# A change to a kernel

A Trainium2 kernel in Tile. Each change is traced through the code before it is run; then its result is given, and at the end why.

## The inputs

From the reference program:

~~~python
D_MODEL = 2048
BATCH = 1
SEQ = 256
DEPTH = 1
DEC_BATCH = 8
DEC_SEQ = 4
PAST_LEN = 2048
PAGE_SIZE = 128
A_WIDTH = D_MODEL // 2
N_HEADS_A = 4
DV_A = A_WIDTH // N_HEADS_A
DK_A = DV_A // 2
B_WIDTH = D_MODEL - A_WIDTH
DK_B = 128
N_HEADS_B = B_WIDTH // DK_B
DV_B = B_WIDTH // N_HEADS_B
D_FF = 5504
CONV_W = 3
CHUNK = 64
EPS = 1e-5
ALPHA = (2 * DEPTH) ** 0.25
BETA = (8 * DEPTH) ** -0.25
PROJ_SIZES = (N_HEADS_A * DK_A, N_HEADS_A * DK_A, A_WIDTH, N_HEADS_A, N_HEADS_A, A_WIDTH,
              N_HEADS_B * DK_B, N_HEADS_B * DK_B, B_WIDTH, B_WIDTH)
D_IN = sum(PROJ_SIZES)
kernel_name = 'hymba_mlstm_hgrn2_convffn_deepnorm_adaln_step'
_first_inputs = setup_inputs
_narrow_inputs = setup_inputs
~~~

The reference program's inputs, by name, type and shape:

~~~text
x_prompt: float32 [1, 256, 2048]
x_sample: float32 [8, 4, 2048]
state_mlstm_C: float32 [1, 8, 4, 128, 256]
state_mlstm_n: float32 [1, 8, 4, 128]
state_mlstm_m: float32 [1, 8, 4]
state_hgrn_S: float32 [1, 8, 8, 128, 128]
cache_ffn_conv: float32 [1, 8, 2, 5504]
c_prompt: float32 [1, 2048]
c_sample: float32 [8, 2048]
hgrn_lb_logits: float32 [2, 1024]
w_ada: float32 [1, 2048, 12288]
b_ada: float32 [1, 12288]
w_in: float32 [1, 2048, 7176]
b_gate_a: float32 [1, 2, 4]
norm_a: float32 [1, 1024]
norm_b: float32 [1, 1024]
w_out: float32 [1, 2048, 2048]
ln1_g: float32 [1, 2048]
ln1_b: float32 [1, 2048]
w_up: float32 [1, 2048, 11008]
conv_w: float32 [1, 3, 5504]
conv_b: float32 [1, 5504]
w_down: float32 [1, 5504, 2048]
ln2_g: float32 [1, 2048]
ln2_b: float32 [1, 2048]
~~~

## The kernel

This version passes the check below. Parts that the changes do not touch are left out, as marked.

~~~python
from contextlib import ExitStack
import numpy as np
import concourse.bacc as bacc
import concourse.bass as bass
import concourse.tile as tile
from concourse import mybir
from concourse.bass_utils import run_bass_kernel_spmd
F32 = mybir.dt.float32
F32R = mybir.dt.float32r
U8 = mybir.dt.uint8
AF = mybir.ActivationFunctionType
ALU = mybir.AluOpType
PSUM = bass.MemoryType.PSUM
P = 128
D = 2048
KT = 16
TP = 256
NB = 8
TS = 4
T = TP + NB * TS
SP0 = T - P
HA, HB = 4, 8
DVA = 256
DFF = 5504
NF = DFF // P
EPS = 1e-5
ALPHA = 2.0 ** 0.25
BIG = 3.0e38
GK = 8
NT = 72
NL = 3
NH = 4
NR = 4
NA = 3
NPRE = 9
STAGE = ()
LOPOOL = ()
AD0 = 168
UNITS = (3, 3, 0, 3)
WIDTH = 3
SPACING = 5
KG = (2, 2, 4, 4, 4)
ADA_K = (2, 2, 4, 4, 4)
NSPLIT = 28
NUP = 3
LEVELS = (1, 2, 4, 8, 16, 32, 64)
CHUNKS = (15, 14, 14)
PK = {}
_o = 0
for _n, _w in (("b_ada", 96), ("norm_a", 8), ("norm_b", 8), ("ln1_g", 16), ("ln1_b", 16), ("ln2_g", 16),
               ("ln2_b", 16), ("conv_w", 3 * NF), ("conv_b", NF), ("lb", 16)):
    PK[_n] = (_o, _o + _w)
    _o += _w
NPK = _o
CC = {}
TW = 96
_o = 0
for _n, _w in (("ident", P), ("i4", 32), ("bm3", NB), ("cap", 416), ("dmask", T)):
    CC[_n] = (_o, _o + _w)
    _o += _w
NCC = _o
def _constants():
    c = np.zeros((P, NCC), np.float32)
    def put(name, a):
        c[: a.shape[0], CC[name][0]:CC[name][1]] = a
    p = np.arange(P)
    put("ident", np.eye(P, dtype=np.float32))
    t = np.arange(TP)
    tok = SP0 + p
    ts = TP + np.arange(NB * TS)
    same = (tok[:, None] >= TP) & ((tok[:, None] - TP) // TS == (ts[None, :] - TP) // TS)
    ok = np.concatenate([p[:, None] <= t[None, :], p[:, None] <= p[None, :],
                         same & (tok[:, None] <= ts[None, :])], 1)
    put("cap", np.where(ok, BIG, -BIG).astype(np.float32))
    put("dmask", np.concatenate([np.eye(P), np.eye(P), tok[:, None] == ts[None, :]], 1).astype(np.float32))
    put("bm3", ((p[:, None] % 32) // TS == np.arange(NB)[None, :]).astype(np.float32))
    put("i4", np.tile(np.eye(32, dtype=np.float32), (4, 1)))
    first = np.zeros(T, bool)
    first[TP::TS] = True
    rows = np.zeros((HA, 2, T), np.float32)
    rows[:, 0] = np.where(first, 0.0, 1.0)
    rows[:, 1] = np.where(first, -BIG, 0.0)
    lm = np.zeros((P, len(LEVELS), T // 2), np.float32)
    for i, m in enumerate(LEVELS):
        def pair(s, u):
            return (s // (2 * m) == u // (2 * m)) & (s % (2 * m) < m)
        r = p[p % (2 * m) >= m]
        lm[:, i, :P] = np.tile(pair(p[:, None], r[None, :]), (1, 2))
        if m < TS:
            r = ts[ts % (2 * m) >= m]
            lm[:, i, P:] = (tok[:, None] >= TP) & pair(tok[:, None], r[None, :])
    return c, lm.reshape(P, -1), rows
WIN_ORDER = []
for _g in range(4):
    WIN_ORDER += [("a", _g), ("b", 2 * _g), ("b", 2 * _g + 1)]
Y_ORDER = [k for kind, h in WIN_ORDER for k in ((2 * h, 2 * h + 1) if kind == "a" else (8 + h,))]
O_QA, O_KA, O_VA, O_IA, O_FA, O_OA, O_FB, O_QB, O_VB, O_GB = (
    0, 512, 1024, 2048, 2052, 2056, 3080, 4104, 5128, 6152)
def head_cols(kind, h):
    if kind == "a":
        return [O_QA + h * P, O_KA + h * P, O_VA + h * DVA, O_VA + h * DVA + P, O_OA + h * DVA, O_OA + h * DVA + P]
    return [O_FB + h * P, O_QB + h * P, O_VB + h * P, O_GB + h * P]
def _ada_units():
    u, k = [], 0
    for n in ADA_K:
        u.append([16 * m + k + q for m in range(2) for q in range(n)])
        k += n
    return u + [[16 * m + 8 * z + q for q in range(8)] for m in range(2, 6) for z in range(2)]
UNITS_ADA = _ada_units()
STEPS_ADA = [(u, g) for u, f in enumerate(UNITS_ADA) for g in range(2 * len(f))]
class K:
    def __init__(self, ctx, tc, i, o):
        self.ctx, self.tc, self.nc, self.i, self.o = ctx, tc, tc.nc, i, o
        self.n = 0
    def nm(self, s):
        self.n += 1
        return f"{s}_{self.n}"
    def tt(self, out, a, b, op, eng=None):
        (eng or self.nc.vector).tensor_tensor(out=out, in0=a, in1=b, op=op)
    def stt(self, out, a, s, b, op0, op1):
        self.nc.vector.scalar_tensor_tensor(out=out, in0=a, scalar=s, in1=b, op0=op0, op1=op1)
    def tsc(self, out, a, s1, s2, op0, op1=None, eng=None):
        kw = {} if op1 is None else {"op1": op1}
        (eng or self.nc.vector).tensor_scalar(out=out, in0=a, scalar1=s1, scalar2=s2, op0=op0, **kw)
    def act(self, out, a, f, **kw):
        self.nc.scalar.activation(out, a, f, **kw)
    def mm(self, out, lhsT, rhs, start, stop, **kw):
        self.nc.tensor.matmul(out, lhsT, rhs, start=start, stop=stop, **kw)
    def ps(self, w, tag="sd"):
        return self.psum.tile([P, w], F32, tag=tag, name=self.nm(tag), bufs={"mm": 2, "ad": 1, "sd": 5}[tag])
    def t288(self, dt=F32):
        return self.misc.tile([P, T], dt, tag="t", name=self.nm("t"), bufs=NT)
    def pk(self, name, j, n=1):
        a = PK[name][0] + j
        return self.pks[:, a:a + n]
    def cst(self, name, rows=P):
        a, b = CC[name]
        return self.cs[:rows, a:b]
    def split(self, src, hi=None, lo=None):
        hi = self.t288(F32R) if hi is None else hi
        lo = self.t288(F32R) if lo is None else lo
        self.nc.scalar.copy(hi, src)
        self.tt(lo, src, hi.bitcast(F32), ALU.subtract)
        return hi, lo
    def queue_weights(self):
        i, q = self.i, []
        for g, ks in enumerate(KG):
            if g == len(KG) - 1:
                q.append(i["w_gate"])
            q += [i[f"w_in_a{g}"][p] for p in range(NSPLIT * ks // GK)]
        for n in range(56 - NSPLIT):
            q += [i["w_in_b"][n][:, z * GK:(z + 1) * GK] for z in range(2)]
        q += [i["w_out_a"][n] for n in range(KT)]
        q += [i["w_out_b"][z, p] for z in range(2) for p in range(KT // 2)]
        q += [i["w_up_a"][g, p] for g in range(4) for p in range(NUP)]
        j = 0
        for c, nk in enumerate(CHUNKS):
            for n in range(2 * max(j, NUP), 2 * (j + nk)):
                q += [i["w_up_b"][n - 2 * NUP][:, z * GK:(z + 1) * GK] for z in range(2)]
            j += nk
            for n in range(KT):
                q += [i[f"w_down{c}"][n][:, :GK], i[f"w_down{c}"][n][:, GK:]]
        self.wq = q
        self.w_raw, self.w_hi, self.w_lo, self.w_used = [], [], [], 0
    def load_to(self, n):
        while len(self.w_raw) < min(n, len(self.wq)):
            src = self.wq[len(self.w_raw)]
            raw = self.wp.tile([P, 1024], F32, tag="raw", name=self.nm("raw"), bufs=NR)
            w = int(np.prod(src.shape[1:]))
            self.nc.sync.dma_start(raw[:, :w], src.rearrange("p a c -> p (a c)") if len(src.shape) == 3
                                   else src.rearrange("p a b c -> p (a b c)"))
            self.w_raw.append((raw, w))
    def high_to(self, n):
        while len(self.w_hi) < min(n, len(self.wq)):
            self.load_to(len(self.w_hi) + 1)
            raw, w = self.w_raw[len(self.w_hi)]
            hi = self.wp.tile([P, 1024], F32R, tag="whi", name=self.nm("whi"), bufs=NH)
            self.nc.scalar.copy(hi[:, :w], raw[:, :w])
            self.w_hi.append(hi)
    def low_to(self, n):
        while len(self.w_lo) < min(n, len(self.wq)):
            self.high_to(len(self.w_lo) + 1)
            (raw, w), hi = self.w_raw[len(self.w_lo)], self.w_hi[len(self.w_lo)]
            lo = self.wp.tile([P, 1024], F32R, tag="wlo", name=self.nm("wlo"), bufs=NL)
            self.tt(lo[:, :w], raw[:, :w], hi[:, :w].bitcast(F32), ALU.subtract)
            self.w_lo.append(lo)
    def granule(self):
        n = self.w_used
        self.w_used += 1
        self.low_to(n + NL - 1)
        self.high_to(n + NH - 1)
        self.load_to(n + NL + NR - 1)
        return self.w_hi[n], self.w_lo[n]
    def products(self, ps, hl, c0, xs, first, last, w=P):
        hi, lo = hl
        for q, (xh, xl) in enumerate(xs):
            c = slice(c0 + q * w, c0 + (q + 1) * w)
            self.mm(ps, hi[:, c], xh, first and q == 0, False)
            self.mm(ps, hi[:, c], xl, False, False)
            self.mm(ps, lo[:, c], xh, False, last and q == len(xs) - 1)
    def project(self, xs):
        ps = self.ps(T, "mm")
        for k in range(0, len(xs), GK):
            part = xs[k:k + GK]
            self.products(ps, self.granule(), 0, part, k == 0, k + GK >= len(xs))
            self.slot()
        return ps
    def tick(self):
        for g in list(self.bg):
            if next(g, self) is self:
                self.bg.remove(g)
    def slot(self):
        self.tick()
        self.credit += self.rate
        while self.credit >= 1.0:
            self.credit -= 1.0
            self.ada_step()
        self.since += 1
        for g in list(self.active):
            if next(g, self) is self:
                self.active.remove(g)
    def later(self, *fs):
        def run():
            for f in fs:
                f()
                yield
        self.bg.append(run())
    def settle(self):
        while self.bg:
            self.tick()
    def ada_load(self, n):
        while len(self.ad_raw) < min(n, len(STEPS_ADA)):
            s = len(self.ad_raw)
            ahead = 0 <= s - AD0 < NPRE
            if not ahead and s >= (self.ad_n if s < AD0 else max(self.ad_n, AD0 + NPRE)) + NA:
                break
            if ahead:
                raw = self.pre.tile([P, 1024], F32, tag="apre", name=self.nm("apre"), bufs=NPRE)
            else:
                raw = self.wp.tile([P, 1024], F32, tag="araw", name=self.nm("araw"), bufs=NA)
            self.nc.sync.dma_start(raw, self.i["w_ada"][s])
            self.ad_raw.append(raw)
    def ada_step(self):
        s = self.ad_n
        if s >= self.ad_stop:
            return
        self.ad_n += 1
        self.ada_load(s + NA)
        raw, (u, g) = self.ad_raw[s], STEPS_ADA[s]
        w = 32 * len(UNITS_ADA[u])
        nk = 256 // w
        if g == 0:
            if self.ad_pend is not None and self.ad_pend[0]:
                next(self.ad_pend[1])
            self.ad_ps = self.ps(w, self.ad_tag if u % 2 else "ad")
        for z in range(nk):
            k = nk * g + z
            for q in range(4):
                c = (4 * z + q) * w
                self.mm(self.ad_ps[32 * q:32 * q + 32], self.csp[:, k, :], raw[:, c:c + w], k == 0, k == KT - 1)
        if k == KT - 1:
            self.ad_pend = [True, None]
            self.ad_pend[1] = self.ada_finish(u, self.ad_ps, self.ad_pend)
            self.bg.append(self.ad_pend[1])
    def ada_finish(self, u, ps, pend):
        f = UNITS_ADA[u]
        n = len(f)
        tr = self.misc.tile([P, 256], F32, tag="adsb", name=self.nm("adsb"), bufs=2)[:, :32 * n]
        self.nc.vector.transpose(out=tr, in_=ps)
        pend[0] = False
        tr = tr.rearrange("p (q r) -> p q r", r=32)[:, :, 0:9]
        while f:
            j, which = f[0], f[0] // KT
            m = sum(1 for x in f if x // KT == which)
            self.stt(self.mod[:, j:j + m, :], tr[:, :m], 1.0 if which in (1, 4) else 0.0,
                     self.pk("b_ada", j, m).unsqueeze(2).to_broadcast([P, m, 9]), ALU.add, ALU.add)
            f, tr = f[m:], tr[:, m:]
            if which == 1:
                for k in range(j - KT, j - KT + m):
                    self.bg.append(self.hidden(k))
        yield
    def mp(self, which, n):
        return self.mod[:, 16 * which + n, 0:1]
    def ms(self, which, n):
        return self.mod[:, 16 * which + n, 1:9].unsqueeze(2).to_broadcast([P, NB, TS])
    @staticmethod
    def smp(ap):
        return ap[:, TP:T].rearrange("p (b t) -> p b t", t=TS)
# ... lines 289 to 303 left out
    def colsum(self, ps, t, k, n):
        j = 32 * (k % 4)
        self.mm(ps[j:j + 32], self.ones[:, :32], t, k < 4, k >= n - 4)
    def total(self, ps):
        sb = self.t288()
        self.nc.scalar.copy(sb, ps)
        out = self.ps(T)
        self.mm(out, self.ones, sb, True, True)
        return out
    def log1pexp(self, src):
        e = self.t288()
        self.act(e, src, AF.Abs)
        self.act(e, e, AF.Exp, scale=-1.0)
        self.act(e, e, AF.Ln, bias=1.0)
        return e
    def run(self):
        nc, tc, ctx, i = self.nc, self.tc, self.ctx, self.i
        self.misc = ctx.enter_context(tc.tile_pool(name="misc", bufs=1))
        self.wp = ctx.enter_context(tc.tile_pool(name="wp", bufs=1))
        self.psum = ctx.enter_context(tc.tile_pool(name="psum", bufs=1, space=PSUM))
# ... lines 324 to 336 left out
        self.ad_raw, self.ad_n, self.ad_pend, self.h = [], 0, None, []
        self.ad_stop, self.ad_tag = AD0 - 4, "sd"
        self.start()
        self.mixer()
        self.tail()
    def start(self):
# ... lines 343 to 346 left out
        for k in range(KT):
            nc.sync.dma_start(xs[k], i["xt"][:, k, :])
        self.ada_load(NA)
        a, b = CC["cap"][0], PK["b_ada"][1]
        nc.sync.dma_start(self.cs[:, :a], i["cst"][:, :a])
# ... lines 352 to 382 left out
        self.z = [self.t288() for _ in range(NSPLIT)]
        self.load_to(2)
        for _ in range(2):
            self.tick()
# ... lines 387 to 405 left out
    def partial(self, a, ps, first):
        if first:
            self.nc.scalar.copy(a, ps)
        else:
            self.tt(a, a, ps, ALU.add)
        yield
    def hidden(self, k):
        x = self.xs[k]
        hf = self.t288()
        self.tt(x, x, self.rx, ALU.mult)
        self.tsc(hf[:, :TP], x[:, :TP], self.mp(1, k), self.mp(0, k), ALU.mult, ALU.add)
        self.tt(self.smp(hf), self.smp(x), self.ms(1, k), ALU.mult)
        self.tt(self.smp(hf), self.smp(hf), self.ms(0, k), ALU.add)
        yield
        self.h.append(self.split(hf))
    def mixer(self):
        nc, i = self.nc, self.i
        self.y = [None] * KT
        with self.tc.tile_pool(name="side", bufs=1) as side:
            self.side = side
            self.qm = []
            for j in range(2):
                t = side.tile([P, NB, 32], F32, name=f"qm{j}")
# ... lines 429 to 434 left out
            lmf = side.tile([P, len(LEVELS), T // 2], F32, tag="km", name="lmf", bufs=1)
            nc.sync.dma_start(lmf, i["lm"].rearrange("p (a b) -> p a b", b=T // 2))
            nc.gpsimd.tensor_copy(self.lm, lmf)
            self.hgrn_lb()
            self.ad_tag = "ad"
            hl = self.granule()
            ps = self.ps(T, "mm")
# ... lines 442 to 447 left out
            def ready(t):
                have.append(t)
                kh, n = pend[0]
                if len(have) == n:
                    todo.append((self.mlstm if kh[0] == "a" else self.hgrn, kh[1], list(have)))
                    have.clear()
                    pend.pop(0)
            def feed():
                if todo and g not in self.active and len(self.active) < WIDTH and self.since >= SPACING:
                    f, h, zs = todo.pop(0)
                    self.active.append(f(h, zs))
                    self.since = 0
# ... lines 460 to 462 left out
                    ps = self.ps(T, "mm")
# ... lines 464 to 470 left out
            def fed():
                feed()
                slot()
# ... lines 474 to 490 left out
                    ps = self.ps(T, "mm")
# ... lines 492 to 499 left out
    def hgrn_lb(self):
        side = self.side
        self.lb = side.tile([P, HB], F32, name="lb")
        self.lb1 = side.tile([P, HB], F32, name="lb1")
        m = side.tile([P, HB], F32, name="lbm")
        e = side.tile([P, 2 * HB], F32, name="lbe")
# ... lines 506 to 509 left out
        self.tt(m, e[:, :HB], e[:, HB:], ALU.add)
        self.nc.vector.reciprocal(m, m)
        self.tt(self.lb, e[:, :HB], m, ALU.mult)
        self.tsc(self.lb1, self.lb, -1.0, 1.0, ALU.mult, ALU.add)
    def gates(self, ps):
        nc, i, side = self.nc, self.i, self.side
        H = HA
        row = lambda: self.t288()[:H]
        bg = side.tile([64, 1], F32, name="bg")
        nc.gpsimd.dma_start(bg, i["bg"])
        m0 = side.tile([H, NB], F32, name="m0")
# ... lines 521 to 524 left out
        rp = side.tile([P, T + 72], F32, name="rp")
        self.rp = rp
        nc.gpsimd.memset(rp, 0.0)
        self.em = side.tile([P, T], F32, name="em")
        nc.gpsimd.memset(self.em, 0.0)
# ... lines 530 to 543 left out
        b, g, gm, M = row(), row(), row(), row()
        nc.vector.tensor_tensor_scan(out=b, data0=rmul, data1=xf, initial=0.0, op0=ALU.mult, op1=ALU.add)
        yield
        self.tt(g, logi, b, ALU.subtract)
        nc.vector.tensor_copy(gm, g)
        self.tt(self.smp(gm)[:, :, 0], self.smp(g)[:, :, 0], m0, ALU.max)
        nc.vector.tensor_tensor_scan(out=M, data0=radd, data1=gm, initial=0.0, op0=ALU.add, op1=ALU.max)
        yield
        r4 = rp[:H]
        self.tsc(r4[:, :T], M, -1.0, None, ALU.mult)
        bc = lambda ap: ap.unsqueeze(2).to_broadcast([H, NB, TS])
# ... lines 555 to 565 left out
        mo = side.tile([H, 1 + NB], F32, name="mo")
        nc.vector.tensor_copy(mo[:, 0:1], mt[:, TP - 1:TP])
        nc.vector.tensor_copy(mo[:, 1:], self.smp(mt)[:, :, TS - 1])
        nc.gpsimd.dma_start(self.o["m"], mo)
        yield
        nc.vector.tensor_copy(r4[:, T + 40:T + 72], wk[:, TP:T])
        tp = self.ps(5 * H)
        for q, t0 in enumerate((0, P, SP0)):
# ... lines 574 to 577 left out
        self.gt = side.tile([P, 5, H], F32, name="gt")
        nc.vector.tensor_copy(self.gt, tp.rearrange("p (a b) -> p a b", b=H))
    def to_token_major(self, src, bank):
        for q, t0 in enumerate((0, P, SP0)):
            self.nc.tensor.transpose(bank[:, q * P:(q + 1) * P], src[:, t0:t0 + P], self.cst("ident"))
    def diagonal(self):
        qm = self.qm[self.nq % len(self.qm)]
        self.nq += 1
        qd = qm.rearrange("p b t -> p (b t)")
        return qm, bass.AP(tensor=qd.tensor, offset=qd.offset, ap=[qd.ap[0], [32 + TS, NB], [1, TS]])
    def carried(self, qm, st, w):
        cp = self.ps(w)
        for b in range(NB):
            j = 32 * (b % 4)
            self.mm(cp[j:j + 32], qm[:, b, :], st[:, b, :], b < 4, b >= 4)
        return cp
    def triple(self):
        return self.side.tile([P, 3, 32], F32, tag="tri", name=self.nm("tri"), bufs=5)
    @staticmethod
    def x3(ap):
        return ap.unsqueeze(1).to_broadcast([P, 3, 32])
    def stack(self, out, src):
        self.nc.tensor.transpose(out[:96], src.rearrange("p a b -> p (a b)"), self.cst("ident"))
    def stacked(self, tp, part):
        t = self.side.tile([96, P], F32R, tag="stk", name=self.nm("stk"), bufs=6)
        self.nc.scalar.copy(t, tp[:96])
        r = slice(32 * part, 32 * part + 32)
        self.tt(t[r], tp[r], t[r].bitcast(F32), ALU.subtract)
        return t
    def masked(self, t):
        vm = self.side.tile([96, NB, P], F32R, tag="km", name=self.nm("vm"), bufs=1)
        self.tt(vm, t.bitcast(F32).unsqueeze(1).to_broadcast([96, NB, P]),
                self.cst("bm3", 96).unsqueeze(2).to_broadcast([96, NB, P]), ALU.mult, eng=self.nc.gpsimd)
        return vm
    def outer(self, k3, vm, x):
        u = self.ps(512)
        self.mm(u, k3, vm[:, 4 * x:4 * x + 4, :], True, True)
        return u
    def update(self, st, decay, u, x):
        for b in range(4 * x, 4 * x + 4):
            self.stt(st(b), st(b), decay(b), u[:, (b % 4) * P:(b % 4 + 1) * P], ALU.mult, ALU.add)
    def mlstm(self, h, z):
        nc, side = self.nc, self.side
        q, k, v0, v1, o0, o1 = z
        SC = float(P) ** -0.5
        c0 = side.tile([P, NB, DVA + 1], F32, tag="c0", name=self.nm("c0"), bufs=1)
        nc.sync.dma_start(c0, self.i["c0"][h])
        vs = side.tile([P, 3, DVA + 1], F32, tag="vsa", name=self.nm("vs"), bufs=1)
# ... lines 626 to 633 left out
        bc = self.ps(T + 72)
        self.mm(bc, sel, self.rp, True, True)
        vt = self.ps(512)
        self.to_token_major(v0, vt)
        self.stack(vt[:, 384:], vr[0])
        yield
        dm = side.tile([P, 416], F32, tag="s416", name=self.nm("dm"), bufs=4)
# ... lines 641 to 645 left out
        sc = side.tile([P, NB], F32, tag="sc", name=self.nm("sc"), bufs=2)
        nc.vector.tensor_copy(sc, bc[:, T + 32:T + 40])
        ks = self.triple()
        self.tt(ks, self.x3(k[:, TP:T]), self.x3(bc[:, T + 40:T + 72]), ALU.mult)
# ... lines 650 to 660 left out
        kw = side.tile([P, 2, P], F32, tag="kw", name=self.nm("kw"), bufs=2)
# ... lines 662 to 671 left out
        ci = side.tile([P, DVA + 1], F32, tag="cia", name=self.nm("ci"), bufs=1)
# ... lines 673 to 683 left out
        def attend(lhs, lci):
            o = self.ps(T)
            self.mm(o[:, 0:TP], lhs(0), s[:, 0:TP], True, False)
            self.mm(o[:, P:TP], lhs(1), s[:, TP:384], False, False)
            self.mm(o[:, TP:T], lhs(2), s[:, 384:416], False, False)
            self.mm(o[:, TP:T], lci, self.cst("i4"), False, True)
            return o
        den = attend(lambda a: self.ones, ci[:, DVA:DVA + 1].to_broadcast([P, P]))
        yield
        co = side.tile([P, DVA + 1], F32, tag="co", name=self.nm("co"), bufs=1)
# ... lines 694 to 705 left out
        self.tt(rd, rd, eb, ALU.max)
        nc.vector.reciprocal(rd, rd)
        ce = lambda e: lambda b: c0[:, b, e * P:(e + 1) * P]
        dc = lambda b: sc[:, b:b + 1]
# ... lines 710 to 728 left out
        self.tsc(var, ss, 1.0 / DVA, EPS, ALU.mult, ALU.add)
        rs = self.rstd_of(var, pool=True)
        na = side.tile([P, 2 * NB], F32, tag="na", name=self.nm("na"), bufs=2)
        nc.vector.tensor_reduce(out=na[:, :NB], in_=ks[:, 0, :].rearrange("p (b t) -> p b t", t=TS),
                                axis=mybir.AxisListType.X, op=ALU.add)
        self.tt(na[:, NB:], c0[:, :, DVA], sc, ALU.mult)
# ... lines 735 to 739 left out
        for e in range(2):
            y = self.t288()
            self.stt(y, hs[e], self.pk("norm_a", 2 * h + e), rs, ALU.mult, ALU.mult)
            self.tt(y, y, lse[e], ALU.mult)
            ys.append(y)
# ... lines 745 to 750 left out
    def hgrn(self, h, z):
# ... lines 752 to 766 left out
        def v4(ap, m):
            w = T if m < TS else TP
            return ap[:, :w].rearrange("p (n z m) -> p n z m", z=2, m=m)
        xs = {}
        def decays(m):
            x = xs[m] = self.t288()
            c4, x4 = v4(c, m), v4(x, m)
            self.act(x4[:, :, 1, :], c4[:, :, 1, :], AF.Exp)
            if m == 1:
                nc.gpsimd.tensor_copy(x4[:, :, 0, :], v4(k, m)[:, :, 0, :])
            else:
                end = c4[:, :, 0, m - 1:m].to_broadcast(list(c4[:, :, 0, :].shape))
                self.tt(x4[:, :, 0, :], end, c4[:, :, 0, :], ALU.subtract)
                self.act(x4[:, :, 0, :], x4[:, :, 0, :], AF.Exp)
        def weigh(m):
            x4, c4 = v4(xs[m], m), v4(c, m)
            end = c4[:, :, 0, m - 1:m].to_broadcast(list(c4[:, :, 0, :].shape))
            self.tt(c4[:, :, 1, :], c4[:, :, 1, :], end, ALU.add)
            self.tt(x4[:, :, 1, :], x4[:, :, 1, :], v4(q, m)[:, :, 1, :], ALU.mult)
            if m > 1:
                self.tt(x4[:, :, 0, :], x4[:, :, 0, :], v4(k, m)[:, :, 0, :], ALU.mult, eng=nc.gpsimd)
# ... lines 788 to 802 left out
        def select(m, p):
            as3 = lambda ap: ap.rearrange("p (n m) -> p n m", m=m)
            w = (T if m < TS else TP) // 2
            nc.vector.copy_predicated(v4(a, m)[:, :, 1, :], as3(self.lm[:, LEVELS.index(m), :w]), as3(p))
        vs = side.tile([P, 3, P], F32, tag="vs", name=self.nm("vs"), bufs=WIDTH)
        nc.scalar.copy(vs, vt[:, :384].rearrange("p (a b) -> p a b", b=P))
# ... lines 809 to 812 left out
        a = side.tile([P, 416], F32, tag="s416", name=self.nm("a"), bufs=4)
# ... lines 814 to 823 left out
        eb = side.tile([P, 2, NB, TS], F32, tag="eb", name=self.nm("eb"), bufs=WIDTH)
# ... lines 825 to 827 left out
        s0 = side.tile([P, NB, P], F32, tag="s0", name=self.nm("s0"), bufs=2)
# ... lines 829 to 849 left out
        ci = side.tile([P, P], F32, tag="ci", name=self.nm("ci"), bufs=WIDTH)
# ... lines 851 to 892 left out
        kwt = side.tile([P, 2, P], F32, tag="kw", name=self.nm("kwt"), bufs=2)
# ... lines 894 to 902 left out
        of, sq = self.t288(), self.t288()
# ... lines 904 to 909 left out
        so = side.tile([P, P], F32, tag="so", name=self.nm("so"), bufs=1)
# ... lines 911 to 916 left out
        self.tsc(var, ss, 1.0 / P, EPS, ALU.mult, ALU.add)
        rs = self.rstd_of(var, pool=True)
        yield
        yield
        y = self.t288()
        self.stt(y, of, self.pk("norm_b", h), rs, ALU.mult, ALU.mult)
        self.tt(y, y, lg, ALU.mult)
        self.y[8 + h] = self.split(y)
    def gated(self, r, src, which, n):
        self.stt(r[:, :TP], src[:, :TP], self.mp(which, n), r[:, :TP], ALU.mult, ALU.add)
        t = self.side_t()
        self.tt(t, self.smp(src), self.ms(which, n), ALU.mult)
        self.tt(self.smp(r), self.smp(r), t, ALU.add)
    def side_t(self):
        return self.misc.tile([P, NB, TS], F32, tag="gt", name=self.nm("gt"), bufs=3)
    def moments(self, ws, wq, st):
# ... lines 933 to 950 left out
        while done < KT:
# ... lines 952 to 957 left out
            while k < min(centred, st["ready"]) and len(squared) < 2:
# ... lines 959 to 961 left out
                k += 1
            for eng in (nc.vector, nc.gpsimd):
                if centred < KT:
                    self.tt(r[centred], r[centred], piv, ALU.subtract, eng=eng)
                    centred += 1
            yield
    def closing(self, n, ps, which, st):
        self.gated(self.r[n], ps, which, n)
        yield
        st["ready"] = n + 1
    def tiny(self):
        return self.misc.tile([TW, T // TW], F32, tag="tiny", name=self.nm("tiny"), bufs=24)
    def by_token(self, *pairs):
        n = sum(w.shape[1] for _, w in pairs)
        p = self.ps(T // TW * n)[:TW].rearrange("p (j w) -> p j w", w=n)
        o = 0
        for src, w in pairs:
            k = w.shape[1]
            for j in range(T // TW):
                self.mm(p[:, j, o:o + k], src[:, TW * j:TW * j + TW], w, True, True)
            o += k
        return [p[:, :, q] for q in range(n)]
    def spread(self, v):
        p = self.ps(T)
        for j in range(T // TW):
            self.mm(p[:, TW * j:TW * j + TW], v[:, j:j + 1].to_broadcast([TW, P]), self.cst("ident", TW)[:, :TW], True, True)
        return p
    def kept(self, p, copy=None):
        t = self.t288()
        (copy or self.nc.scalar.copy)(t, p)
        return t
    def rsqrt(self, v, eps, between=None):
        r, q, o = self.tiny(), self.tiny(), self.tiny()
        self.act(r, v, AF.Ln, bias=eps[:TW])
        self.act(r, r, AF.Exp, scale=-0.5)
        if between:
            between()
        self.stt(q, v, eps[:TW], r, ALU.add, ALU.mult)
        self.stt(q, q, -0.5, r, ALU.mult, ALU.mult)
        self.stt(o, q, 1.5, r, ALU.add, ALU.mult)
        return o
    def deviation(self, a1, a2):
        d, v, w = self.tiny(), self.tiny(), self.tiny()
        self.tsc(d, a1, 1.0 / D, None, ALU.mult)
        self.tt(w, d, d, ALU.mult)
        self.stt(v, a2, 1.0 / D, w, ALU.mult, ALU.subtract)
        return d, v
    def constants(self):
        nc, one = self.nc, self.misc.tile
        X = mybir.AxisListType.X
        g, b = self.pk("ln1_g", 0, KT), self.pk("ln1_b", 0, KT)
        self.bm, self.ba = one([P, KT], F32, name="bm"), one([P, KT], F32, name="ba")
        self.k4, self.kd = one([P, 4], F32, name="k4"), one([P, 4], F32, name="kd")
        self.ws = [self.t288()[:, :256].rearrange("p (k c) -> p k c", c=32) for _ in range(2)]
        self.wsq = [self.t288()[:, :256].rearrange("p (k c) -> p k c", c=32) for _ in range(2)]
        for t in self.ws + self.wsq:
            nc.gpsimd.memset(t, 0.0)
            nc.gpsimd.memset(t[:, :, 0:1], 1.0)
        nc.vector.tensor_reduce(out=self.kd[:, 0:1], in_=b, axis=X, op=ALU.add)
        bp = self.ps(1)
        self.mm(bp, self.ones, self.kd[:, 0:1], True, True)
        yield
        self.tsc(self.kd[:, 1:2], bp, 1.0 / D, None, ALU.mult)
        self.tsc(self.bm, b, self.kd[:, 1:2], None, ALU.subtract)
        self.tsc(self.ba, b, ALPHA, None, ALU.mult)
        for z in range(2):
            gz, bz = g[:, z * 8:z * 8 + 8], self.bm[:, z * 8:z * 8 + 8]
            w, q = self.ws[z], self.wsq[z]
            nc.vector.tensor_copy(w[:, :, 1], gz)
            self.tt(q[:, :, 1], gz, gz, ALU.mult)
            self.stt(w[:, :, 2], gz, 2.0, gz, ALU.mult, ALU.mult)
            self.stt(w[:, :, 3], gz, 2.0, bz, ALU.mult, ALU.mult)
        t = self.t288()[:, :4 * KT].rearrange("p (a k) -> p a k", k=KT)
        nc.vector.tensor_copy(t[:, 0], g)
        self.tt(t[:, 1], g, g, ALU.mult)
        self.stt(t[:, 2], g, 2.0, self.bm, ALU.mult, ALU.mult)
        self.tt(t[:, 3], self.bm, self.bm, ALU.mult)
        nc.vector.tensor_reduce(out=self.kd, in_=t, axis=X, op=ALU.add)
        kp = self.ps(4)
        self.mm(kp, self.ones, self.kd, True, True)
        yield
        self.tsc(self.kd, kp, -1.0 / D, None, ALU.mult)
        i4 = self.cst("i4")
        nc.vector.tensor_copy(self.k4[:, 0:1], i4[:, 0:1])
        for w, c in ((1, 0), (2, 1), (3, 2)):
            self.stt(self.k4[:, w:w + 1], i4[:, 0:1], self.kd[:, c:c + 1], i4[:, w:w + 1], ALU.mult, ALU.add)
        self.tsc(self.kd[:, 3:4], kp[:, 3:4], 1.0 / D, EPS, ALU.mult, ALU.add)
    def norms(self):
        nc, r = self.nc, self.r
        s1, s2 = self.sums
        c1, c2 = self.t288(), self.t288()
        nc.scalar.copy(c1, s1)
        nc.vector.tensor_copy(c2, s2)
        self.low_to(self.w_used + NUP)
        a1, a3, a5, a6, a2, a4 = self.by_token((c1, self.k4), (c2, self.cst("i4")[:, :2]))
        def unit(n):
            self.tick()
            for _ in range(n):
                self.ada_step()
        self.ad_tag = "mm"
        unit(UNITS[0])
        d, v = self.deviation(a1, a2)
        dp = self.spread(d)
        e4 = self.tiny()
        def f0(k):
            self.tt(r[k], r[k], db, ALU.subtract, eng=nc.gpsimd)
        def f1(k):
            self.stt(r[k], r[k], self.pk("ln1_g", k), r1b, ALU.mult, ALU.mult)
        def between():
            self.tt(e4, a5, d, ALU.mult)
            self.tt(e4, a4, e4, ALU.subtract)
        r1 = self.rsqrt(v, self.eps, between)
        db = self.kept(dp)
        for k in range(3):
            f0(k)
        unit(UNITS[1])
        r1p = self.spread(r1)
        m2, q = self.tiny(), self.tiny()
        self.stt(m2, a3, 1.0 / D, r1, ALU.mult, ALU.mult)
        self.tt(e4, e4, r1, ALU.mult)
        self.tt(q, m2, m2, ALU.mult)
        self.tt(e4, e4, a6, ALU.add)
        self.tt(e4, e4, r1, ALU.mult)
        self.stt(q, e4, 1.0 / D, q, ALU.mult, ALU.subtract)
        m2p = self.spread(m2)
        r2 = self.rsqrt(q, self.kd[:, 3:4])
        r1b = self.kept(r1p)
        unit(UNITS[2])
        r2p = self.spread(r2)
        m2b = self.kept(m2p)
        for k in range(2):
            f1(k)
        r2b = self.kept(r2p)
        unit(UNITS[3])
        self.ad_tag = "ad"
        h2, ts, hf, hs = self.h2, {}, {}, {}
        def f2(k):
            t = ts[k] = self.t288()
            self.stt(t, r[k], self.bm[:, k:k + 1], m2b, ALU.add, ALU.subtract)
            self.tt(t, t, r2b, ALU.mult)
        def f3(k):
            t = ts.pop(k)
            h = hf[k] = self.t288()
            self.act(h[:, :TP], t[:, :TP], AF.Identity, scale=self.mp(4, k), bias=self.mp(3, k))
            u = self.side_t()
            self.tt(u, self.smp(t), self.ms(4, k), ALU.mult, eng=nc.gpsimd)
            self.tt(self.smp(h), u, self.ms(3, k), ALU.add, eng=nc.gpsimd)
        def f4(k):
            hi = hs[k] = self.t288(F32R)
            nc.scalar.copy(hi, hf[k])
        def f5(k):
            hi, lo = hs.pop(k), self.t288(F32R)
            self.tt(lo, hf.pop(k), hi.bitcast(F32), ALU.subtract, eng=nc.gpsimd if k in LOPOOL else None)
            h2.append((hi, lo))
        def f6(k):
            self.act(r[k], r[k], AF.Identity, scale=ALPHA, bias=self.ba[:, k:k + 1])
        ups = [self.ps(T, "sd" if n % 2 or n > 2 else "mm") for n in range(2 * NUP)]
        base = self.w_used
        todo = [(0, z, p) for z in range(2) for p in range(NUP)] + [(g, 2, p) for g in range(1, 4) for p in range(NUP)]
        def product():
            g, z, p = todo.pop(0)
            if z == 2:
                hl, k, nk = self.granule(), 4 * g, 4
            else:
                n = base + p
                hl, k, nk = (self.w_hi[n], self.w_lo[n]), 2 * z, 2
                self.w_used += z
            for j in range(2):
                self.products(ups[2 * p + j], hl, j * 512 + k % 4 * P, h2[k:k + nk], k == 0, k + nk == KT)
        for s in range(KT + 10):
            for f, k in ((f2, s), (f4, s - 1), (f3, s), (f5, s - 1), (f1, s + 2), (f6, s - 1), (f0, s + 3)):
                if 0 <= k < KT:
                    f(k)
            if s in STAGE:
                self.low_to(base + NUP + 1 + STAGE.index(s))
            for _ in range(3 if todo and todo[0][0] == 0 else 1):
                if todo and len(h2) >= 4 * todo[0][0] + (4 if todo[0][1] else 2):
                    product()
            self.tick()
        assert not todo
        return ups
    def tail(self):
        nc, i, r = self.nc, self.i, self.r
        with self.tc.tile_pool(name="pre", bufs=1) as self.pre:
            self.ad_stop = 8 * 24
            st = {"ready": 0}
            pad = lambda ws: lambda n: ws[n // 8][:, n % 8, :]
            self.bg.append(self.moments(pad(self.ws), pad(self.wsq), st))
            for p in range(KT // 2):
                hl = self.granule()
                for j in range(2):
                    ps = self.ps(T, "mm")
                    self.products(ps, hl, j * 512, [self.y[k] for k in Y_ORDER[12:]], True, True)
                    self.tick()
                    self.bg.append(self.closing(2 * p + j, ps, 2, st))
                while self.ad_n < min(AD0, AD0 - 4 + 2 * p):
                    self.ada_step()
                self.ada_load(AD0 + min(NPRE + NA, 2 * p))
            self.low_to(self.w_used + NL - 1)
            self.settle()
            self.sums = st["sums"]
            self.h2 = h2 = []
            ups = self.norms()
        with self.tc.tile_pool(name="fin", bufs=1) as fin:
            self.rate = 0.5
            cache = fin.tile([P, NF, NB, 2], F32, name="cache")
            nc.gpsimd.dma_start(cache, i["cache"])
            co = fin.tile([P, NF, 18], F32, name="convo")
            W = TP + 6 * NB
            exts = []
            for j in range(3):
                e = fin.tile([P, W + 2], F32, name=f"ext{j}")
                nc.gpsimd.memset(e[:, 0:2], 0.0)
                exts.append(e)
            def convolve(j, pa, cv, wait=0):
                for _ in range(wait):
                    yield
                ext = exts[j % 3]
                se = ext[:, 2 + TP:].rearrange("p (b t) -> p b t", t=6)
                nc.gpsimd.tensor_copy(se[:, :, 0:2], cache[:, j])
                nc.scalar.copy(ext[:, 2:2 + TP], pa[:, :TP])
                nc.vector.tensor_copy(se[:, :, 2:6], self.smp(pa))
                yield
                self.tsc(cv, ext[:, 0:W], self.pk("conv_w", j), self.pk("conv_b", j), ALU.mult, ALU.add)
                self.stt(cv, ext[:, 1:1 + W], self.pk("conv_w", NF + j), cv, ALU.mult, ALU.add)
                self.stt(cv, ext[:, 2:2 + W], self.pk("conv_w", 2 * NF + j), cv, ALU.mult, ALU.add)
                nc.gpsimd.tensor_copy(co[:, j, 0:2], ext[:, TP:TP + 2])
                nc.gpsimd.tensor_copy(co[:, j, 2:18].rearrange("p (b t) -> p b t", t=2), se[:, :, 4:6])
                yield
                self.act(cv, cv, AF.Gelu)
            def gate(j, cv, pu, ff, wait=0):
                for _ in range(wait):
                    yield
                f = self.t288()
                self.tt(f[:, :TP], cv[:, :TP], pu[:, :TP], ALU.mult)
                cs = bass.AP(tensor=cv.tensor, offset=cv.offset + TP + 2, ap=[cv.ap[0], [6, NB], [1, TS]])
                self.tt(self.smp(f), cs, self.smp(pu), ALU.mult)
                yield
                ff[j] = (self.split(f, *(fin.tile([P, T], F32R, tag="ff", name=self.nm("ff"), bufs=31) for _ in range(2))))
            j0 = 0
            for ci, nk in enumerate(CHUNKS):
                ff = [None] * nk
                for j in range(j0, j0 + nk):
                    cv = fin.tile([P, W], F32, tag="cv", name=self.nm("cv"), bufs=3)
                    if j < NUP:
                        self.bg.append(convolve(j, ups[2 * j], cv, j))
                        self.bg.append(gate(j, cv, ups[2 * j + 1], ff, j + 3))
                        if j == 0:
                            self.tick()
                        continue
                    pa = self.project(h2)
                    self.bg.append(convolve(j, pa, cv))
                    pu = self.project(h2)
                    self.bg.append(gate(j - j0, cv, pu, ff))
                last = ci == len(CHUNKS) - 1
                if ci == 0:
                    while self.ad_n < 8 * 24:
                        self.ada_step()
                if last:
                    st = {"ready": 0}
                    one = lambda n: self.ones[:, :32]
                    self.bg.append(self.moments(one, one, st))
                for n in range(KT):
                    ps = self.ps(T, "mm")
                    self.products(ps, self.granule(), 0, ff[:GK], True, False)
                    self.slot()
                    if n == 0:
                        while None in ff:
                            self.tick()
                        if last:
                            nc.scalar.preload_act_table_set("natural_log_exp_and_others")
                    self.products(ps, self.granule(), 0, ff[GK:], False, True)
                    self.slot()
                    if last:
                        self.bg.append(self.closing(n, ps, 5, st))
                    else:
                        self.later(lambda n=n, ps=ps: self.gated(r[n], ps, 5, n))
                j0 += nk
            self.settle()
            nc.gpsimd.dma_start(self.o["conv"], co)
            c1, c2 = self.t288(), self.t288()
            nc.scalar.copy(c1, st["sums"][0])
            nc.vector.tensor_copy(c2, st["sums"][1])
            one = self.cst("i4")[:, :1]
            d, v = self.deviation(*self.by_token((c1, one), (c2, one)))
            rt = self.rsqrt(v, self.eps)
            rs = self.kept(self.spread(rt))
            self.tt(d, d, rt, ALU.mult)
            d = self.kept(self.spread(d), nc.vector.tensor_copy)
            eng = [nc.gpsimd if k % 3 == 2 else nc.vector for k in range(KT)]
            def scale(k):
                self.tt(r[k], r[k], rs, ALU.mult, eng=eng[k])
            for k in range(3):
                scale(k)
            for k in range(KT):
                self.tt(r[k], r[k], d, ALU.subtract, eng=eng[k])
                if k + 3 < KT:
                    scale(k + 3)
                g, b = self.pk("ln2_g", k), self.pk("ln2_b", k)
                if k > 10 and k % 2:
                    self.tsc(r[k], r[k], g, b, ALU.mult, ALU.add)
                else:
                    self.act(r[k], r[k], AF.Identity, scale=g, bias=b)
                nc.sync.dma_start(self.o["y"][:, k, :], r[k])
def _tiles(w, ncol):
    k = w.shape[0] // P
    return np.ascontiguousarray(w.reshape(k, P, ncol, P).transpose(2, 1, 0, 3))
def _features(a):
    a = np.asarray(a)
    f = a.shape[-1]
    a = a.reshape(a.shape[:-1] + (f // P, P))
    n = a.ndim
    return np.ascontiguousarray(a.transpose((n - 1, n - 2) + tuple(range(n - 2))))
def prepare(inp):
    g = {k: np.asarray(v) for k, v in inp.items()}
    arr = {}
    x = np.concatenate([g["x_prompt"].reshape(TP, D), g["x_sample"].reshape(NB * TS, D)], 0)
    arr["xt"] = _features(x)
    arr["ct"] = _features(np.concatenate([g["c_prompt"], g["c_sample"]], 0))
    w_ada = g["w_ada"][0].reshape(KT, P, 6 * KT, 4, 32)
    steps = []
    for f in UNITS_ADA:
        w = w_ada[:, :, f].transpose(1, 0, 3, 2, 4).reshape(P, -1, 1024)
        steps += [w[:, n] for n in range(w.shape[1])]
    arr["w_ada"] = np.ascontiguousarray(np.stack(steps))
    w_in = g["w_in"][0]
    cols = np.concatenate([np.arange(c, c + P) for kh in WIN_ORDER for c in head_cols(*kh)])
    wt = _tiles(w_in[:, cols], 56)
    k0 = 0
    for n, ks in enumerate(KG):
        nj = GK // ks
        arr[f"w_in_a{n}"] = np.ascontiguousarray(
            wt[:NSPLIT, :, k0:k0 + ks].reshape(NSPLIT // nj, nj, P, ks, P).transpose(0, 2, 1, 3, 4))
        k0 += ks
    arr["w_in_b"] = np.ascontiguousarray(wt[NSPLIT:])
    wg = np.zeros((D, 64), np.float32)
    wg[:, 0:HA] = w_in[:, O_IA:O_IA + HA]
    wg[:, 32:32 + HA] = w_in[:, O_FA:O_FA + HA]
    arr["w_gate"] = np.ascontiguousarray(wg.reshape(KT, P, 64).transpose(1, 0, 2))
    bg = np.zeros((64, 1), np.float32)
    bg[0:HA, 0] = g["b_gate_a"][0, 0]
    bg[32:32 + HA, 0] = g["b_gate_a"][0, 1]
    arr["bg"] = bg
    arr["m0"] = np.ascontiguousarray(g["state_mlstm_m"][0].T)
    wo = _tiles(g["w_out"][0].reshape(KT, P, D)[Y_ORDER].reshape(D, D), KT)
    arr["w_out_a"] = np.ascontiguousarray(wo[:, :, :GK])
    arr["w_out_b"] = np.ascontiguousarray(
        wo[:, :, GK:].reshape(KT // 2, 2, P, 2, 4, P).transpose(3, 0, 2, 1, 4, 5))
    wu = _tiles(g["w_up"][0], 2 * NF)
    wu = wu.reshape(2, NF, P, KT, P).transpose(1, 0, 2, 3, 4).reshape(2 * NF, P, KT, P)
    arr["w_up_a"] = np.ascontiguousarray(
        wu[:2 * NUP].reshape(NUP, 2, P, 4, 4, P).transpose(3, 0, 2, 1, 4, 5))
    arr["w_up_b"] = np.ascontiguousarray(wu[2 * NUP:])
    k0 = 0
    for c, nk in enumerate(CHUNKS):
        arr[f"w_down{c}"] = _tiles(g["w_down"][0][k0 * P:(k0 + nk) * P], KT)
        k0 += nk
    c0 = np.concatenate([g["state_mlstm_C"][0], g["state_mlstm_n"][0][..., None]], -1)
    arr["c0"] = np.ascontiguousarray(c0.transpose(1, 2, 0, 3))
    arr["s0"] = np.ascontiguousarray(g["state_hgrn_S"][0].transpose(1, 2, 0, 3))
    arr["cache"] = _features(g["cache_ffn_conv"][0])
    parts = {
        "norm_a": _features(g["norm_a"][0]), "norm_b": _features(g["norm_b"][0]),
        "ln1_g": _features(g["ln1_g"][0]), "ln1_b": _features(g["ln1_b"][0]),
        "ln2_g": _features(g["ln2_g"][0]), "ln2_b": _features(g["ln2_b"][0]),
        "b_ada": _features(g["b_ada"][0]),
        "conv_w": _features(g["conv_w"][0]).transpose(0, 2, 1).reshape(P, 3 * NF),
        "conv_b": _features(g["conv_b"][0]),
        "lb": _features(g["hgrn_lb_logits"]).transpose(0, 2, 1).reshape(P, 2 * HB),
    }
    pk = np.zeros((P, NPK), np.float32)
    for k, (a, b) in PK.items():
        pk[:, a:b] = parts[k]
    arr["pk"] = pk
    arr["cst"], arr["lm"], arr["rows"] = _constants()
    return arr
OUTS = {
    "y": (P, KT, T), "m": (HA, 1 + NB), "cp": (HA, P, DVA + 1), "cs": (HA, P, NB, DVA + 1),
    "sp": (HB, P, P), "ss": (HB, P, NB, P), "conv": (P, NF, 18),
}
def build(arr):
    nc = bacc.Bacc("TRN2", target_bir_lowering=False, num_devices=1)
    i = {k: nc.dram_tensor(k, v.shape, mybir.dt.from_np(v.dtype), kind="ExternalInput").ap() for k, v in arr.items()}
    o = {k: nc.dram_tensor("o_" + k, s, F32, kind="ExternalOutput").ap() for k, s in OUTS.items()}
    with tile.TileContext(nc) as tc:
        with tc.manual_schedule(), ExitStack() as ctx:
            K(ctx, tc, i, o).run()
    return nc
# ... lines 1350 to 1362 left out
def kernel(**inputs):
    arr = prepare(inputs)
    nc = build(arr)
    r = run_bass_kernel_spmd(nc, [arr], core_ids=[0])
    return finish({k: r.results[0]["o_" + k] for k in OUTS})
~~~

## The check

Each version is built for the chip and then run in the instruction-level simulator with its race detector on. The run must end, and the outputs must be finite and agree with the reference within bounds. A version can fail by a data race, a semaphore race, a deadlock, NaN or inf, wrong values, a read of memory that it has not written, or a refusal by the build. The simulator fills memory that was never written with NaN and refuses most reads of bytes that still belong to an earlier tile. Tile gives a tile its slot at its first write; tiles of one tag take their slots in the order in which the code first writes them, while other ready work may be reordered; a deadlock over slots is found when the kernel is built.

## Change 1, to the kernel above

~~~diff
--- before.py
+++ after.py
@@ -40,7 +40,7 @@
 WIDTH = 3
 SPACING = 5
 KG = (2, 2, 4, 4, 4)
-ADA_K = (2, 2, 4, 4, 4)
+ADA_K = (2, 2, 2, 2, 4, 4)
 NSPLIT = 28
 NUP = 3
 LEVELS = (1, 2, 4, 8, 16, 32, 64)
@@ -1245,9 +1245,10 @@
             one = self.cst("i4")[:, :1]
             d, v = self.deviation(*self.by_token((c1, one), (c2, one)))
             rt = self.rsqrt(v, self.eps)
-            rs = self.kept(self.spread(rt))
+            rp = self.spread(rt)
             self.tt(d, d, rt, ALU.mult)
-            d = self.kept(self.spread(d), nc.vector.tensor_copy)
+            dp = self.spread(d)
+            rs, d = self.kept(rp), self.kept(dp)
             eng = [nc.gpsimd if k % 3 == 2 else nc.vector for k in range(KT)]
             def scale(k):
                 self.tt(r[k], r[k], rs, ALU.mult, eng=eng[k])
~~~

### Trace

1. Hunks in order.
 - Hunk 1: `ADA_K` goes from (2,2,4,4,4) to (2,2,2,2,4,4). It feeds `_ada_units`, `UNITS_ADA`, `STEPS_ADA`, the host packing of `w_ada`, the width `w` of `ad_ps`, and the parity test `self.ad_tag if u % 2 else "ad"`, so it can touch PSUM tags "ad", "sd" and "mm".
 - Hunk 2: in the closing norm, the two `spread` results `rp` and `dp` (tag "sd") are both made before either copy. The copy of `dp` moves from VectorE to the default `nc.scalar.copy`.

2. Unit sizes. Before: 4,4,8,8,8 and then eight of 8, which is 13 units. After: 4,4,4,4,8,8 and then eight of 8, which is 14 units. Steps are `2 * len(f)`: 8+8+16+16+16 = 64 before and 8·4+16·2 = 64 after, plus 128, so 192 = `8 * 24` both times. `AD0` = 168 and the stops keep their step numbers.

3. Is a four-feature unit still well formed? `w` = 128 and `nk` = 2, so one step reads 2·4·128 = 1024 columns and eight steps reach k = 15. `prepare` reshapes with the same `UNITS_ADA`. In `ada_finish`, `tr` is 128 wide and n = 4, with features k, k+1, 16+k, 16+k+1. The `while f` loop takes m = 2 twice, and `hidden` is appended for the right two k. Shapes and data agree.

4. The parity is different. The eight later units were numbers 5..12 and are now 6..13. Steps 160..175 were unit 11 and are now unit 12; steps 176..191 were unit 12 (even, always "ad") and are now unit 13 (odd, whatever `ad_tag` holds). Question: what does `ad_tag` hold at step 176?

5. Value of `ad_n`. Before the tail, `ad_stop` is `AD0 - 4` = 164. In the tail, `while self.ad_n < min(AD0, AD0 - 4 + 2 * p)` runs it to 164 at p=0, 166 at p=1, 168 at p=2, and no further up to p=7. That loop calls `tick`, not `slot`, so no credit steps are added. `norms` starts at 168.

6. In `norms`, `self.ad_tag = "mm"` precedes `unit(UNITS[0])`. With (3,3,0,3) the calls run 168-170, 171-173, none, and 174-176. Step 175 ends unit 12 and queues its finish. Step 176 has g == 0: it runs the pending transpose, then executes `self.ad_ps = self.ps(w, self.ad_tag if u % 2 else "ad")` with u = 13. `self.ad_tag = "ad"` comes only after `unit(UNITS[3])`, so the tile, A, is of tag "mm". Before the change u was 12 and the tag was "ad".

7. Count the "mm" slots: `bufs` is 2. Step 176 writes A with its first matmul. Then `ups` uses "mm" for n = 0 and n = 2, since n = 1 and n > 2 are "sd". The first `product` writes `ups[0]` (B). The second, p = 1, writes `ups[2]` (C). The first writes are ordered A, B, C, so C needs A or B released.

8. Can A be released first? Its accumulation needs steps 177..191 and then the transpose in `ada_finish`. `norms` contains no further `unit` or `ada_step` after step 176; its loop calls only `tick`. The remaining steps come from `slot` inside `project`, or from `while self.ad_n < 8 * 24`, both in the "fin" part, after `norms` returns.

9. Can B be released first? `ups[0]` accumulates through the `todo` entries up to g = 3, emitted after C's first matmul, and is read by `convolve(0, ...)`, appended only after `norms`. So B is also held.

10. TensorE order: C's first matmul stands before A's remaining matmuls and B's remaining products. `build` uses `tc.manual_schedule()`, so code order is taken as each engine's order. The Trainium skill's TensorE page says matmuls start and complete in program order, with only weight loads pulled ahead. C waits for a release that needs matmuls queued behind it: a cycle.

11. Hunk 2 for completeness: `rp` reads `rt` and not `d`, so `self.tt(d, d, rt, ALU.mult)` does not disturb it. `rp`, `dp` and the `by_token` tile are three "sd" tiles, and even two more for the sums would make the five available. ScalarE may read PSUM. Nothing fails there.

12. The omitted lines of `start` and `mixer` settle how early units meet the other PSUM users; no guess is made there. The certain printed fault is three live "mm" tiles on two slots inside `norms`, with both holders finishing behind the waiter. The forecast is a slot deadlock, found when the kernel is built.

Verdict before the run: it deadlocks (chance of passing: 4 in 100).

### Result

The version deadlocked.

~~~text
DeadlockException: Deadlock detected!
Tile raw_1809_9554 (needed by I-9555, InstDMACopy from kernel.py::170) is waiting for a slot of tag 'raw' of pool 'wp' (bufs=4); all of that tag's slots are held by raw_1696_9057, raw_1709_9121, raw_1806_9548, raw_1808_9552.
Tile mm_1755_9334 (needed by I-9390, InstMatmult from kernel.py::128) is waiting for a slot of tag 'mm' of pool 'psum' (bufs=2); all of that tag's slots are held by mm_1752_9327, mm_1753_9332.
Tile whi_1804_9544 (needed by I-9545, InstTensorCopy from kernel.py::178) is waiting for a slot of tag 'whi' of pool 'wp' (bufs=4); all of that tag's slots are held by whi_1695_9055, whi_1708_9119, whi_1728_9219, whi_1802_9540.
Tile wlo_1803_9542 (needed by I-9543, InstTensorTensor from kernel.py::119) is waiting for a slot of tag 'wlo' of pool 'wp' (bufs=3); all of that tag's slots are held by wlo_1707_9117, wlo_1718_9177, wlo_1729_9221.
If the tiles on a line above must be live at the same time, raise bufs= for their tag or give some of them another tag.
  line 1366, in kernel: nc = build(arr)
  line 1347, in build: with tile.TileContext(nc) as tc:
~~~

## Trying a fix

Steps 6 to 10 hold: `mm_1752_9327` is step 176's tile, `mm_1753_9332` is `ups[0]`, and the waiting `mm_1755_9334` is `ups[2]`. The `raw`, `whi` and `wlo` lines follow from that stall. Unit 13 needs tag "ad" inside `norms`, as unit 12 had before.

~~~diff
--- before.py
+++ after.py
@@ -1059,5 +1059,5 @@
             for _ in range(n):
                 self.ada_step()
-        self.ad_tag = "mm"
+        self.ad_tag = "ad"
         unit(UNITS[0])
         d, v = self.deviation(a1, a2)
~~~

Step 176 now takes the one "ad" slot, after `next(self.ad_pend[1])` has issued unit 12's transpose, so `ups[0]` and `ups[2]` have both "mm" slots. From step 160 on the tags match the passing kernel. The remaining risk lies in the shifted parity and smaller units beside left-out lines of `start` and `mixer`, and in the closing norm, where `rp` and `dp` hold two of five "sd" slots. That risk looks small. Chance of passing: 90 in 100.

The patched version passed the check.

The run confirms that with step 176 on "ad" the build completes and the results agree; the patched version was not run on a chip. The patch cures the fault and keeps both hunks, though hunk 2 was not tested alone. Unit 13's first matmul now waits for unit 12's transpose, as the unit opened at step 176 did in the passing kernel, and the later `self.ad_tag = "ad"` is redundant. Ending `UNITS` in 2 would instead move step 176 past `norms`; that was not run.

## Why change 1 failed

A PSUM slot is freed only after every access to its tile, so a tile whose last matmuls are issued after `norms` must not take one of the two "mm" slots that `ups` needs inside it. The rule comes from slot allocation combined with the code order that `manual_schedule` keeps. Before the change, parity protected these lines: the unit opened at step 176 was even and took "ad" whatever `ad_tag` held, so the "mm" setting was idle.

On a chip. The build stops while the instructions are being ordered, so no program exists and nothing reaches a chip.

The trace in hindsight. The forecast was right, for the right cause; steps 4 to 9 decided it, with step 6 placing step 176 on "mm". Step 10 relied on `manual_schedule` keeping code order; the result agrees. The trace did not foresee the "raw", "whi" and "wlo" waits. Step 11's "Nothing fails there" allowed for a count of the sums in `moments` that is not printed; the failing build settled nothing about it, but the patched version keeps those lines unchanged and passed.

To carry over. When a change alters the number of units in a list whose index parity picks a pool tag, renumber the later units and check which tag each first write takes, and whether that tag's other tiles can be released before it is needed.
